# A change to a kernel

A Trainium2 kernel in Tile. Each change is traced through the code before it is run; then its result is given, and at the end why.

## The inputs

From the reference program:

~~~python
D_MODEL = 1024
BATCH = 1
SEQ = 512
DEPTH = 1
GRID_W = 64
CTX_LEN = 256
EPS = 1e-6
N_MOD = 6
SSD_EXPAND = 2
D_SSD = SSD_EXPAND * D_MODEL
SSD_HEADDIM = 64
SSD_HEADS = D_SSD // SSD_HEADDIM
SSD_GROUPS = 4
SSD_HPG = SSD_HEADS // SSD_GROUPS
SSD_STATE = 128
SSD_CONV = 3
SSD_CHUNK = 128
D_BC = SSD_GROUPS * SSD_STATE
D_XBC = D_SSD + 2 * D_BC
DT_MIN = 1e-3
DT_MAX = 1e-1
ATT_HEADS = 16
ATT_KV_HEADS = 4
ATT_GROUP = ATT_HEADS // ATT_KV_HEADS
ATT_HEADDIM = 64
WINDOW = 128
ATT_BLOCK = 128
D_Q = ATT_HEADS * ATT_HEADDIM
D_KV = ATT_KV_HEADS * ATT_HEADDIM
ROPE_BASE = 10000.0
D_FF = 2816
FFN_CONV = 3
N_BRANCH = 2
Z0 = 0
XBC0 = Z0 + D_SSD
DT0 = XBC0 + D_XBC
Q0 = DT0 + 2 * SSD_HEADS
K0 = Q0 + D_Q
V0 = K0 + D_KV
G0 = V0 + D_KV
D_IN = G0 + N_BRANCH * D_MODEL
DEPTH_2 = 4
N_MIXERS = 3
N_SGU_LAYERS = (DEPTH_2 + 2) // 3
N_RWKV_LAYERS = (DEPTH_2 + 1) // 3
N_MLA_LAYERS = DEPTH_2 // 3
RMS_EPS = 1e-6
SGU_WIDTH = 2 * D_MODEL
SGU_CHUNK = 128
SGU_GROUPS = 8
MLA_ROPE = 64
def setup_inputs(seed=0):
    out = dict(first_inputs(seed))
    for name, value in second_inputs(seed + 1).items():
        if name != "x":
            out[name + "_2"] = value
    return out
def setup_inputs(seed=0):
    import zlib
    import numpy as np
    out = dict(_drawn_inputs(seed))
    spreads = {}
    factors = {'ctx': 3.501,
     'b_mod': 4.769,
     'norm1_g': 3.985,
     'norm2_g': 3.273,
     'ssd_conv_b': 8.0,
     'ssd_d': 26.944,
     'ssd_norm_g': 6.044,
     'att_sink': 8.0,
     'ffn_conv_b': 8.0,
     'ctx_2': 4.617,
     'c_ctx_2': 2.815,
     'sgu_gain_2': 8.0,
     'sgu_b_s_2': 8.0,
     'rwkv_w_lora1_2': 4.47,
     'rwkv_w_lora2_2': 4.64,
     'rwkv_a0_2': 8.0,
     'rwkv_k_k_2': 8.0,
     'rwkv_k_a_2': 8.0,
     'rwkv_ln_gain_2': 8.0,
     'rwkv_ln_bias_2': 8.0,
     'mla_q_norm_2': 8.0,
     'mla_kv_norm_2': 8.0,
     'mla_w_uq_2': 3.778,
     'mla_qk_gain_q_2': 8.0,
     'mla_qk_gain_k_2': 8.0}
    for name, (base, spread) in spreads.items():
        noise = np.random.default_rng([zlib.crc32(name.encode()), seed]).standard_normal(out[name].shape)
        drawn = base * np.exp(spread * noise) if base else spread * noise
        out[name] = __import__('jax').numpy.asarray(drawn.astype(out[name].dtype))
    for name, factor in factors.items():
        out[name] = (out[name] * factor).astype(out[name].dtype)
    return out
~~~

## The kernel

This version passes the check below. Parts that the changes do not touch are left out, as marked.

~~~python
from contextlib import ExitStack
from itertools import chain
import numpy as np
import concourse.bass as bass
import concourse.tile as tile
from concourse import mybir
F32 = mybir.dt.float32
F32R = mybir.dt.float32r
BF16 = mybir.dt.bfloat16
AF = mybir.ActivationFunctionType
ALU = mybir.AluOpType
PSUM = bass.MemoryType.PSUM
DRAM = bass.MemoryType.DRAM
AX = mybir.AxisListType
P = 128
D = 1024
L = 512
LC = 256
# ... lines 19 to 25 left out
class Core:
# ... lines 27 to 54 left out
    def nm(self, s):
        self.uid += 1
        return f"{s}_{self.uid}"
# ... lines 58 to 88 left out
    def mod(self, wsrc, bias, conds, outs, mul=1.0, add=0.0, gain=None):
# ... lines 90 to 101 left out
        for acc, out in zip(accs, outs):
# ... lines 103 to 117 left out
            if gain is not None:
                nc.vector.tensor_tensor(out, out, gain, op=ALU.mult)
        yield
    def pump(self, n=1):
        while n > 0 and self.modq:
            try:
                next(self.modq[0][1])
                n -= 1
            except StopIteration:
                self.modq.pop(0)
# ... lines 128 to 130 left out
    def mod_pe(self, pool, wsrc, bias, conds, outs, add=0.0, gain=None):
        nc = self.nc
        pv = [self.pg.tile([P, L], F32, tag="g", name=self.nm("pmv")) for _ in range(2)]
        for k2 in range(0, KD, 2):
# ... lines 135 to 139 left out
            for k in range(2):
                for w in (hi, lo):
                    for j in range(2):
                        nc.tensor.matmul(pv[j][0:4, :], conds[:, k2 + k, :], w[:, k, j * L:(j + 1) * L],
                                         start=k2 + k == 0 and w is hi, stop=k2 + k == KD - 1 and w is lo)
# ... lines 145 to 150 left out
        for c, out in enumerate(outs):
            nc.vector.scalar_tensor_tensor(out, pt[:, :, c], add, bias, op0=ALU.add, op1=ALU.add)
            nc.vector.tensor_tensor(out, pt[:, :, 2 + c], out, op=ALU.add)
            if gain is not None:
                nc.vector.tensor_tensor(out, out, gain, op=ALU.mult)
    def ss_add(self, accs, b, k, pool, scale=1.0, eng=None, tag="t1"):
# ... lines 157 to 162 left out
        if k == KD - 1:
            accs.append(sq)
# ... lines 165 to 193 left out
    def norm_mod(self, blocks, n, s1, sh, pool, tag, keep=None, dst=None, rs=None):
        nc = self.nc
        if rs is None:
            rs = self.rms_rows(blocks, n, D, pool)
        out = []
        for fb in range(KD):
            t = pool.tile([P, n], F32, tag="t2", bufs=2, name=self.nm("nt"))
            nc.vector.scalar_tensor_tensor(t, blocks[fb], s1[:, fb:fb + 1], rs, op0=ALU.mult, op1=ALU.mult)
            if keep is not None:
                nc.scalar.activation(keep[fb], t, AF.Identity, bias=sh[:, fb:fb + 1])
                continue
            if dst is not None:
# ... lines 206 to 211 left out
            out.append((hi, lo))
        return out
    def gemm(self, ps, w, X, f0, n0=0, n=None, fw=P, k0=0, first=True, last=True):
        kt = w[0].shape[1]
        for k in range(kt):
            x = X[k0 + k]
            b = x if n is None else (x[0][:, n0:n0 + n], x[1][:, n0:n0 + n])
            mm = self.mm3(ps, (w[0][:, k, f0:f0 + fw], w[1][:, k, f0:f0 + fw]), b,
                          first and k == 0, last and k == kt - 1)
        return mm
# ... lines 222 to 225 left out
def sgu_values(K, pool, X, nt, wv, fcs, vs, ssq, outer=(), nv=8):
    nc = K.nc
    for fc in fcs:
        wt = [K.w(wv[fc, a], [P, 4, 256]) for a in range(2)]
        vt = pool.tile([P, nt, 256], F32, tag="v", bufs=nv, name=K.nm("v"))
        jobs = [range(nt)] if fc in outer else [(t,) for t in range(nt)]
        for ts in jobs:
# ... lines 233 to 242 left out
        vs.append(vt)
def sgu_rest(K, pool, x, n, X, vs, ssq, wuz, wout, gain, ws, bs, gate, done=None):
    nc = K.nc
    nt = n // P
    F = 2 * D
# ... lines 248 to 253 left out
    S = []
    for fb in range(16):
# ... lines 256 to 280 left out
        S.append((hi, lo))
        if fb % 4 == 3:
            q = fb // 4
            for o in range(4):
                w = K.w(wout[q, o], [P, 4, 256])
                for j in range(2):
                    fo = o * 2 + j
                    po = K.pg.tile([P, n], F32, tag="g", name=K.nm("po"))
                    K.gemm(po, w, S, j * P, k0=q * 4)
# ... lines 290 to 293 left out
T = L + LC
CH = 64
NS = T // CH
class Rwkv:
    def __init__(self, K, ctx, W):
        self.K, self.W, self.c_h = K, W, ExitStack()
        nc, tc = K.nc, K.tc
        self.keep = keep = ctx.enter_context(tc.tile_pool(name="rk", bufs=1, side="right"))
        for n in ("mu", "w0", "a0", "k_k", "k_a", "ln_gain", "ln_bias", "r_k", "bones2", "rmask"):
            t = keep.tile(list(W[n].shape), F32, name="r_" + n)
# ... lines 304 to 313 left out
        K, nc = self.K, self.K.nc
# ... lines 315 to 320 left out
    def run(self, ctx, ctx_shift, XD, xc_in, gates):
        K, W = self.K, self.W
# ... lines 323 to 325 left out
        FE = [[[dp.tile([P, NS, P], F32, name=f"fe{hp}_{d}{j}") for j in range(2)] for d in range(2)] for hp in range(8)]
        TD = [dp.tile([64, NS, 4, CH], F32, name=f"td{hp}") for hp in range(8)]
        RD = [dp.tile([P, T], F32, name=f"rd{hp}") for hp in range(8)]
        ZD = [dp.tile([P, T], F32, name=f"zd{hp}") for hp in range(8)]
        VT = [dp.tile([T, D], F32, name=f"vt{d}") for d in range(2)]
        KN = [[dp.tile([P, T], F32, name=f"{n}{hp}") for n in ("kd", "nk")] for hp in range(8)]
        XVZ = [[dp.tile([P, T + 1], F32, name=f"x{n}{k}") for k in range(KD)] for n in "vz"]
        gam = self.keep.tile([P, 16, NS], F32, name="gam")
        bon = self.keep.tile([P, 8, NS, 2], F32, name="bon")
        with ExitStack() as c1:
            xa = c1.enter_context(tc.tile_pool(name="rxa", bufs=1))
            K.open_w(c1, 2, 3)
            rf = c1.enter_context(tc.tile_pool(name="rf", bufs=1))
# ... lines 339 to 343 left out
            ri = c_i.enter_context(tc.tile_pool(name="ri", bufs=1, side="right"))
            K.pw = c_s.enter_context(tc.tile_pool(name="rpw", bufs=1, space=PSUM, side="right"))
            with ExitStack() as c2:
                K.open_ps(c2, 4, 3)
                K.pool_w = (0, 1, 2)
                rv, rd = (c2.enter_context(tc.tile_pool(name=n, bufs=1)) for n in ("rv", "rd"))
                late = _rwkv_features(K, xa, rf, rv, rd, ri, X, W, lo1, RD, KN, FE, TD, gam, bon, XVZ, ZD, VT)
        K.pool_w = (2,)
        c_o, c_xc = ExitStack(), ExitStack()
        ok = c_o.enter_context(tc.tile_pool(name="rko", bufs=1))
        O = [ok.tile([P, T], F32, name=f"ro{hp}") for hp in range(8)]
        pool = c_s.enter_context(tc.tile_pool(name="rs1", bufs=1))
        late_pool = c_s.enter_context(tc.tile_pool(name="rs2", bufs=1))
        psc = c_s.enter_context(tc.tile_pool(name="rsc", bufs=1, space=PSUM, side="right"))
        with ExitStack() as c2:
            pool0 = c2.enter_context(tc.tile_pool(name="rs0", bufs=1, side="right"))
            psp = c2.enter_context(tc.tile_pool(name="rsp", bufs=1, space=PSUM))
            scan = _rwkv_scan(K, (pool0, pool, late_pool), psc, psp, W, FE, TD, VT, ZD, O, gam, bon, late)
            next(scan)
        c_i.close()
        K.open_w(ctx, 2, 2, side="right")
        keep = c_xc.enter_context(tc.tile_pool(name="xc", bufs=1, side="right"))
# ... lines 366 to 368 left out
        with ExitStack() as c3:
            K.pg = c3.enter_context(tc.tile_pool(name="re", bufs=3, space=PSUM))
            pool = c3.enter_context(tc.tile_pool(name="ro", bufs=1, side="right"))
            parts = (xc, cgate, CT), (None, gate, LT)
            def gemms(fb):
# ... lines 374 to 376 left out
                def steps():
                    jobs = [(0, 0), (0, 1), (1, 0), (1, 1)]
                    if fb == 0:
                        jobs.remove((0, 1))
                        for k in range(KD):
                            for i, j in jobs:
                                mm = part(i, j, (k,))
                            yield mm
                        jobs, pss[1][0] = [(0, 1)], new(0)
                    for i, j in jobs:
                        yield part(i, j, range(KD))
                def part(i, j, ks):
                    w, sl = ws[j], parts[i][2]
                    for k in ks:
                        mm = K.mm3(pss[j][i], (w[0][:, k, :], w[1][:, k, :]), [x[:, sl] for x in X[k]], k == 0, k == KD - 1)
                    return mm
                return pss, steps()
            X = []
            for fb in range(8):
                if fb == 6:
                    pss, steps = gemms(0)
                    for _ in range(6):
                        mm = next(steps)
                    for rest in scan:
                        pass
                    with tc.issue_after(mm.ins):
# ... lines 403 to 407 left out
                X.append(tuple(pool.tile([P, T], F32R, name=K.nm("ox")) for _ in range(2)))
                K.split(*X[fb], O[fb], fb)
# ... lines 410 to 416 left out
            for fb in range(8):
                if fb % 2 == 0:
                    if fb:
                        pss, steps = gemms(fb)
                    for _ in steps:
                        pass
# ... lines 423 to 434 left out
def _rwkv_proj(K, X, wsrc, l0=LC + 1, last=False):
    pc = K.pg.tile([P, LC], F32, tag="g", name=K.nm("pc"))
    pl = K.pg.tile([P, L], F32, tag="g", name=K.nm("pl"))
    for a in range(2):
        w = K.w(wsrc[a], [P, 4, P])
        K.gemm(pc, w, X, 0, 0, LC, k0=4 * a, first=a == 0, last=a == 1)
        mm = K.gemm(pl, w, X, 0, l0, L, k0=4 * a, first=a == 0, last=a == 1)
    return (pc, pl, mm) if last else (pc, pl)
def _rwkv_project(K, ctx, xa, fp, h, xx, ctx_shift, W, KN, XVZ):
# ... lines 444 to 447 left out
    ALL, XC, XL = slice(0, T + 1), slice(0, LC), slice(LC + 1, T + 1)
# ... lines 449 to 466 left out
    def lora(i, fn):
        X = [variant(4 + i, k, pool) for k in range(KD)]
# ... lines 469 to 482 left out
    XK = [variant(1, k, xa, (XL,)) for k in range(KD)]
    lo1 = [[xa.tile([P, T], F32R, name=f"lo{i}{d}") for d in range(2)] for i in range(2)]
    steps = side()
    def chain(hp, k):
        nc.sync.dma_start(KN[hp][0], k)
        sq = temp("th", "sq")
        nc.scalar.activation(sq, k, AF.Square, scale=nkk_v[:, hp:hp + 1])
        ps = K.pm.tile([P, 12], F32, tag="m", name=K.nm("pkk"))
        for t in range(6):
            nc.tensor.matmul(ps[:, 2 * t:2 * t + 2], sq[:, t * P:(t + 1) * P], W["bones2"], start=True, stop=True)
        rs = K.rs_small(ps, 12, 1.0, 1e-12)
        nc.scalar.activation(sq.rearrange("p (c o) -> p c o", o=64), rs.rearrange("p (c o) -> p c o", o=1).to_broadcast([P, 12, 64]), AF.Copy)
        return hp, k, sq
# ... lines 496 to 522 left out
    next(steps)
    K.pool_w = ()
    jobs = []
    for hp in range(NFIRST, 8):
        if ks:
            jobs = [chain(fb, k) for fb, k in enumerate(ks)]
            ks = ()
        pc, pl, mm = _rwkv_proj(K, XK, W["w_in"][1, hp], last=True)
        with tc.issue_after(mm.ins):
            for job in jobs:
                norm(*job)
        k = temp("ak", "k")
        with tc.high_priority():
            nc.scalar.activation(k[:, CT], pc, AF.Copy)
            nc.scalar.activation(k[:, LT], pl, AF.Copy)
            jobs = [chain(hp, k)]
# ... lines 539 to 541 left out
        if hp in (4, 5):
            next(steps)
    XR = [variant(0, k, xa) for k in range(KD)]
    next(steps)
    norm(*jobs[0])
    return XR, lo1
def _rwkv_features(K, xa, fp, rv, rd, ipool, X, W, lo1, RD, KN, FE, TD, gam, bon, XVZ, ZD, VT):
# ... lines 549 to 570 left out
    def inputs(hp):
        out = []
        for n, src in zip(("k", "nkk", "r"), (*KN[hp], RD[hp])):
            out.append(pool.tile([P, T], F32, tag=n, bufs=1 if n == "k" else 2, name=K.nm(n)))
# ... lines 575 to 579 left out
    def copies(o, ps, d=0):
        for sl, p in ps:
            if (sl is CT) == (d == 0):
# ... lines 583 to 591 left out
    def values(fb):
        ps = list(product(2, fb))
        for d in range(2):
            o = out("pvf")
            copies(o, ps, d)
            for q in range(2):
# ... lines 598 to 602 left out
                nc.sync.dma_start(VT[d][q * 384:(q + 1) * 384, fb * P:(fb + 1) * P].rearrange("(t p) f -> p t f", p=P), v)
    def gates(hp):
# ... lines 605 to 608 left out
        nc.sync.dma_start(ZD[hp], o)
    def load(src):
        X.clear()
        for k in range(KD):
# ... lines 613 to 618 left out
            X.append((hi, lo))
    def fill():
        for fn, src in zip((receptance, values, gates), (None, *XVZ)):
            if src:
                load(src)
            for fb in range(8):
                yield fn(fb)
    def direction(hp, d, k, r, nkk, l2):
# ... lines 627 to 641 left out
        B, KK = slice(d * CH, d * CH + CH), slice(CH - d * CH, P - d * CH)
# ... lines 643 to 664 left out
        for q, n in ((0, 8), (8, 4)):
            pM = K.pm.tile([P, n, CH], F32, tag="m", name=K.nm("pM"))
            for c in range(n):
                for h in range(2):
                    rows = slice(h * 64, h * 64 + 64)
                    mm = nc.tensor.matmul(pM[rows, c, :], bk[rows, q + c, B], ra[rows, q + c, 64:128], start=True, stop=True)
# ... lines 671 to 688 left out
        return mt[1], a, (mm, last)
    def bonus(hp, r, aks):
# ... lines 691 to 696 left out
            nc.tensor.matmul(pb[0:64, c, :], kds[:, c * CH:(c + 1) * CH], W["bones2"], start=True, stop=True)
        nc.vector.tensor_copy(bon[64:128, hp], pb[0:64])
    def inverses(hp):
        while done and done[0][0] <= hp:
            p = done.pop(0)[1]
            yield from inverse(p)
    def inverse(p):
        return _rwkv_inverse(K, ipool, mts[p], TL[p], TV[p], tt, TD[p])
    def diagonal(i):
        return _rwkv_diagonal(K, ipool, MD, TL, TV, i)
    mts, done = {}, []
    filler = fill()
    next(filler)
    nxt = inputs(0)
    for hp in range(8):
        k, nkk, r = nxt
        l2 = K.w(W["lora2"][hp], [P, 4, P])
        for d in range(2):
            oth = slice(64 - d * 64, 128 - d * 64)
            nc.gpsimd.memset(l2[1].bitcast(F32)[oth].rearrange("p (i d) f -> p i d f", d=2)[:, :, d, :], 0.0)
        next(filler, None)
        if hp < 7:
            nxt = inputs(hp + 1)
        next(filler, None)
        with K.tc.high_priority(PRIO):
            d0 = direction(hp, 0, k, r, nkk, l2)
        with K.tc.issue_after(d0[2][0].ins), K.tc.issue_after(d0[2][1].ins):
            for _ in inverses(hp):
                pass
        next(filler, None)
        with K.tc.high_priority(PRIO):
            d1 = direction(hp, 1, k, r, nkk, l2)
            mts[hp], aks, _ = zip(d0, d1)
            bonus(hp, r, aks)
        if 0 < hp < 4:
            for _ in diagonal(hp - 1):
# ... lines 733 to 739 stand in the diff
def _rwkv_diagonal(K, pool, MD, TL, TV, i):
    nc = K.nc
    lm = pool.tile([P, 32, 32], F32, tag="lm", bufs=1, name=K.nm("lm"))
    nc.sync.dma_start(lm, MD.rearrange("p b c d h s t -> (p b c d h) s t")[i * P:(i + 1) * P])
    lw = pool.tile([P, 32, 32], F32, tag="lw", bufs=1, name=K.nm("lw"))
    nc.gpsimd.memset(lw, 0.0)
    nc.gpsimd.memset(lw.rearrange("l s t -> l (s t)")[:, ::33], 1.0)
    for u in range(31, 0, -1):
        tm = pool.tile([P, 16, 17], F32, tag="tm", bufs=2, name=K.nm("tm"))
        tv = tm.rearrange("l a b -> l (a b)")[:, 0:u * (32 - u)].rearrange("l (a b) -> l a b", a=u)
# ... lines 750 to 756 stand in the diff
    u0 = i * P
    while u0 < (i + 1) * P:
        hp, u = divmod(u0, 96)
        n = min(96 - u, (i + 1) * P - u0)
        l0 = u0 - i * P
        nc.sync.dma_start(TL[hp][u:u + n], lw[l0:l0 + n])
        if u < 48:
            m = min(48 - u, n)
            nc.scalar.dma_start(TV[hp][u:u + m], lt[l0:l0 + m])
        u0 += n
    yield
def _rwkv_inverse(K, pool, mts, tl, tv, tt, td):
    nc = K.nc
    for b in range(2):
        nc.sync.dma_start(tt[32 * b:32 * b + 32, :, :, 32 * b:32 * b + 32].rearrange("s c u t -> s (c u) t"),
                          tl[48 * b:48 * b + 48].rearrange("u s t -> s u t"))
    v1 = pool.tile([P, NS, 2, 32], F32, tag="v1", bufs=1, name=K.nm("v1"))
# ... lines 774 to 779 stand in the diff
            pq = K.pw.tile([P, 6, 2, 32], F32, tag="w", name=K.nm("pq"))
            for c in range(6):
                for d in range(2):
                    nc.tensor.matmul(pq[32:64, c, d, :], mts[d][rows, q + c, :], v1[rows, q + c, d, :], start=True, stop=True)
            qs = v1[:, 6 * h:6 * h + 6]
            nc.scalar.activation(qs[32:64], pq[32:64], AF.Copy)
            yield
            pw = K.pw.tile([P, 6, 2, 32], F32, tag="w", name=K.nm("pw"))
            for c in range(6):
                for d in range(2):
                    nc.tensor.matmul(pw[0:32, c, d, :], qs[32:64, c, d, :], tt[32:64, q + c, d * 2 + h, 32:64], start=True, stop=True)
            nc.scalar.activation(tt[0:32, q:q + 6, h::2, 32:64], pw[0:32], AF.Copy)
            yield
    nc.sync.dma_start(td, tt)
def _rwkv_scan(K, pools, psum, psp, W, FE, TD, VT, ZD, O, gam, bon, late):
    nc = K.nc
    pool = pools[1]
    mk = W["rmask"].rearrange("p d (o t) -> p d o t", o=1).to_broadcast([P, 2, 2, P])
    ysv, own = {}, {}
    ZR, VR = (slice(0, 64), slice(64, 128)), (slice(64, 128), slice(0, 64))
    HR = ZR
    def operands(n, q):
        if (n % 2, q) not in own:
            pool = pools[n % 2]
            new = lambda n, *shape: pool.tile([P, 4, 2, *shape], F32, name=K.nm(n))
            ar, zv, td, bk = new("ar", 2, P), new("zv", 2, CH), new("td", 2, CH), new("bk", P)
            for h in range(2):
                nc.gpsimd.memset(ar[HR[1 - h], :, :, h, :], 0.0)
            for d in range(2):
                nc.gpsimd.memset(zv[ZR[d], :, d], 0.0)
                nc.gpsimd.memset(td[ZR[d], :, d], 0.0)
            own[n % 2, q] = ar, zv, td, bk
        return own[n % 2, q]
    def prepare(n, q, hp, seg, out):
        st = slice(seg * 4, seg * 4 + 4)
# ... lines 815 to 821 stand in the diff
                nc.sync.dma_start(ar[HR[h], :, d, h, :], FE[hp][d][0][HR[h], st])
        for d in range(2):
            nc.sync.dma_start(td[VR[d], :, d], TD[hp][:, st, 2 * d:2 * d + 2])
            v = VT[d][seg * 256:seg * 256 + 256, hp * P:(hp + 1) * P].rearrange("(i p) f -> p i f", p=CH)
            nc.sync.dma_start(zv[VR[d], :, d].rearrange("p i h v -> p i (h v)"), v)
        yield
        for d in range(2):
            ks = pools[1].tile([P, 4, P], F32, tag="ks", bufs=2, name=K.nm("ks"))
            pb = psp.tile([P, 4, P], F32, tag="pb", name=K.nm("pb"))
            gc = gam[:, hp * 2 + d, seg * 4:seg * 4 + 4].rearrange("p (c o) -> p c o", o=1)
            nc.gpsimd.tensor_tensor(ks, kb[:, :, d, :], gc.to_broadcast([P, 4, P]), op=ALU.mult)
# ... lines 833 to 848 stand in the diff
        c2 = psum.tile([P, 8, CH], F32, tag="c2", bufs=2, name=K.nm("c2"))
        px, pS, pz, py = c1[:, 0:2], c1[:, 2:4], (c2[:, 0:2], c1[:, 4:6]), c2[:, 2:4]
        for h in range(2):
            for d in range(2):
                nc.tensor.matmul(px[VR[d], h, :], aq[:, d, h, 64:128], zv[:, i, d, h, :], start=True, stop=False)
            for d in range(2):
# ... lines 855 to 865 stand in the diff
        S2 = pool.tile([P, 2, CH], F32, tag="S", bufs=4, name=K.nm("S"))
# ... lines 867 to 892 stand in the diff
            if i == 0:
                tiles[q] = tiles.pop((hp, seg))
                if seg == 0:
                    states[q] = pool.tile([P, 2, CH], F32, tag="S", bufs=4, name=K.nm("S"))
                    nc.gpsimd.memset(states[q], 0.0)
# ... lines 898 to 929 stand in the diff
    m = 2 * sum(r[-1] for r in runs)
    yv = pool.tile([P, m, CH], F32, tag="y", bufs=2, name=K.nm("y"))
    z = pool.tile([P, m * 32], F32, tag="oz", bufs=2, name=K.nm("oz"))
    y3, vo = yv[R], yv[V]
    y = y3.rearrange("p (i h) v -> p i h v", h=2)
    mn, va, rs = (K.sm.tile([P, 8], F32, tag=n, name=K.nm(n))[R, 0:m] for n in ("mn", "va", "vr"))
    def bc(ap):
        return ap.rearrange("p (a o) -> p a o", o=1).to_broadcast([64, m, CH])
    j, at = 0, []
    for y0, y1, c, i, n in runs:
        ts, js = slice((c + i) * CH, (c + i + n) * CH), slice(j, j + n)
        at.append((ts, slice(j * CH, (j + n) * CH), slice(c + i, c + i + n), slice(2 * j, 2 * (j + n))))
        nc.sync.dma_start(vo[:, 2 * j:2 * (j + n)].rearrange("p (i h) v -> p i (h v)", h=2),
                          VT[0][ts, hp * P:(hp + 1) * P].rearrange("(i p) f -> p i f", p=CH))
        nc.sync.dma_start(z[:, at[-1][1]], ZD[hp][:, ts])
        nc.scalar.activation(y[:, js], y1[V, ::-1][:, i:i + n], AF.Copy)
        nc.vector.tensor_tensor(y[:, js], y0[R, i:i + n], y[:, js], op=ALU.add)
        j += n
    nc.vector.reduce_sum(mn, y3, axis=AX.X)
    nc.vector.tensor_scalar(mn, mn, 1.0 / CH, None, op0=ALU.mult)
    eng.tensor_tensor(y3, y3, bc(mn), op=ALU.subtract)
    sq = pool.tile([P, m, CH], F32, tag="ysq", bufs=1, name=K.nm("ysq"))
    nc.scalar.activation(sq[R], y3, AF.Square)
    nc.vector.reduce_sum(va, sq[R], axis=AX.X)
    nc.vector.tensor_scalar(va, va, 1.0 / CH, 64e-5, op0=ALU.mult, op1=ALU.add)
    nc.gpsimd.tensor_tensor(rs, va, K.mhalf[R, :m], op=ALU.pow)
    eng.tensor_tensor(y3, y3, bc(rs), op=ALU.mult)
# ... lines 957 to 962 stand in the diff
    b = pool.tile([P, m * 32], F32, tag="ob", bufs=2, name=K.nm("ob"))
    b3 = b.rearrange("p (i t) -> p i t", t=CH)
    nc.scalar.activation(b3, pt[:, :, 1], AF.Identity, bias=W["ln_bias"][:, hp:hp + 1])
    nc.vector.scalar_tensor_tensor(b3, pt[:, :, 0], W["ln_gain"][:, hp:hp + 1], b3, op0=ALU.mult, op1=ALU.add)
    for ts, js, _, _ in at:
        eng.tensor_tensor(O[hp][:, ts], b[:, js], z[:, js], op=ALU.mult)
NGATES = 12
def mla(K, x, xc, rows, c_xc, mods, W):
    nc, tc = K.nc, K.tc
    (scl, scc), (shl, shc), (gate,) = mods
    dp = K.dram
    ZD = [dp.tile([P, L], F32, name=f"mz{h}") for h in range(16)]
    OD = [dp.tile([P, L], F32, name=f"mo{h}") for h in range(16)]
    with ExitStack() as cx:
        keep = cx.enter_context(tc.tile_pool(name="mk", bufs=1))
        kr = [keep.tile([P, T], F32R, name=f"kr{n}") for n in "hab"]
        for hh in range(2):
            nc.gpsimd.memset(kr[1 + hh][64 - hh * 64:128 - hh * 64].bitcast(F32), 0.0)
        ssr = keep.tile([P, 6], F32, name="ssr")
        c_in = ExitStack()
        def rope(pool, dst_f, src):
            sw = pool.tile([P, L], F32, tag="sw", bufs=1, name=K.nm("sw"))
            for r0 in (0, 64):
                nc.scalar.activation(sw[r0:r0 + 32], src[r0 + 32:r0 + 64], AF.Copy)
                nc.scalar.activation(sw[r0 + 32:r0 + 64], src[r0:r0 + 32], AF.Copy)
            nc.gpsimd.tensor_tensor(sw, sw, sinT, op=ALU.mult)
            nc.vector.tensor_tensor(dst_f, src, cosT, op=ALU.mult)
            nc.vector.tensor_tensor(dst_f, dst_f, sw, op=ALU.add)
        with ExitStack() as c1:
            K.open_ps(c1)
            c_a, c_z, made, vpool = ExitStack(), ExitStack(), {}, []
            pool = c_a.enter_context(tc.tile_pool(name="ma", bufs=1))
            XC = K.norm_mod(xc, LC, scc, shc, pool, "c", rs=K.rows(rows[0], 2))
            c_xc.close()
            inp = c_in.enter_context(tc.tile_pool(name="mi", bufs=1, side="right"))
            kvn = [(inp.tile([P, T], F32R, name=f"kvh{i}"), inp.tile([P, T], F32R, name=f"kvl{i}")) for i in range(2)]
            cqn = [(inp.tile([P, L], F32R, name=f"cqh{i}"), inp.tile([P, L], F32R, name=f"cql{i}")) for i in range(6)]
# ... lines 1000 to 1005 left out
            XL = [tuple(zp.tile([P, L], F32R, name=f"xl{i}{k}") for i in range(2)) for k in range(KD)]
# ... lines 1007 to 1015 left out
            for X, sl in ((XC, CT), (XL, LT)):
                ps = [K.pg.tile([P, sl.stop - sl.start], F32, tag="g", name=K.nm("pkv")) for _ in ws]
                for _ in zip(*(K.gemm_steps(p, w, X) for p, w in zip(ps, ws))):
                    pass
# ... lines 1020 to 1050 left out
            def gates(hs):
                for h in hs:
# ... lines 1053 to 1058 left out
                    nc.scalar.dma_start(ZD[h], z)
# ... lines 1060 to 1065 left out
            for h in range(NGATES, 16):
                if h >= 12:
                    next(make)
                gates((h,))
            c_z.close()
        if True:
            K.open_ps(c2, 2, 1)
            pool = c2.enter_context(tc.tile_pool(name="mv", bufs=1))
            vpool.append(pool)
            psum = c2.enter_context(tc.tile_pool(name="mhp", bufs=1, space=PSUM))
            last = iter(())
            for h in range(16):
                while h not in made:
                    next(make)
                Ps = []
                ops = made.pop(h)
                if h == 15:
                    c_in.close()
                    po = c_in.enter_context(tc.tile_pool(name="mo", bufs=1, side="right"))
                    OD[14:] = [tuple(po.tile([P, L], F32R, name=f"oe{i}{j}") for j in range(2)) for i in range(2)]
                    first = mla_out(K, po, OD[:8], W["w_out"], 0, x, gate)
                for _ in _mla_scores(K, pool, psum, h, ops, kr, Ps):
                    next(last, None)
                    if h + 1 not in made:
                        next(make, None)
                    next(last, None)
                for _ in last:
                    pass
                if h == 15:
                    for _ in first:
                        pass
                last = _mla_values(K, pool, psum, h, ops, Ps, ZD, OD)
            for _ in last:
                pass
# ... lines 1100 to 1109 left out
def mla_out(K, pool, src, wdram, a, x, gate):
    nc = K.nc
    X = []
    for i, s in enumerate(src):
# ... lines 1114 to 1118 left out
        X.append(s)
# ... lines 1120 to 1124 left out
def _mla_heads(K, pool, vpool, tmp, W, cqn, kvn, ssr, rope, made):
    nc = K.nc
    SC = 192.0 ** -0.5
    for hp in range(8):
# ... lines 1129 to 1139 left out
        for q, n in ((qp, "qp"), (qrf, "qr")):
            S = [pool.tile([P, L], F32R, tag=f"{n}{hh}", bufs=2, name=K.nm(n)) for hh in range(2)]
            for hh in range(2):
                rows, oth = slice(hh * 64, hh * 64 + 64), slice(64 - hh * 64, 128 - hh * 64)
                nc.scalar.activation(S[hh][rows], q[rows], AF.Copy)
                nc.vector.tensor_tensor(S[hh][oth], q[rows], S[hh][rows].bitcast(F32), op=ALU.subtract)
            QR.append(S)
# ... lines 1147 to 1209 left out
def _mla_scores(K, pool, psum, h, operands, kr, Ps):
    nc = K.nc
    qnx, qp, qr, knx, vx, rqs, rqn, rkb = operands
    for t in range(4):
# ... lines 1214 to 1230 left out
        Ps.append(sc)
        yield
def _mla_values(K, pool, psum, h, operands, Ps, ZD, OD):
# ... lines 1234 to 1236 left out
    nc.sync.dma_start(z, ZD[h])
# ... lines 1238 to 1256 left out
def attention(K, XL, XC, W, GD, AD, steps):
    nc, tc = K.nc, K.tc
    with ExitStack() as cx:
        pool = cx.enter_context(tc.tile_pool(name="at", bufs=1))
# ... lines 1261 to 1314 left out
        def fill():
            def queries(blk):
                w = K.w(W["w_q"][blk], [P, KD, P])
                pl = K.pg.tile([P, L], F32, tag="g", name=K.nm("pl"))
                yield from K.gemm_steps(pl, w, XL)
                q = rope(pl)
                S = []
                for hh in range(2):
                    rows, oth = slice(hh * 64, hh * 64 + 64), slice(64 - hh * 64, 128 - hh * 64)
                    s = pool.tile([P, L], F32R, tag=f"q{hh}", bufs=3, name=K.nm("qs"))
                    nc.scalar.activation(s[rows], q[rows], AF.Copy)
                    nc.vector.tensor_tensor(s[oth], q[rows], s[rows].bitcast(F32), op=ALU.subtract)
                    S.append(s)
                made[blk] = S
            def gates(i):
                w = K.w(W["w_g"][i], [P, KD, P])
                pl = K.pg.tile([P, L], F32, tag="g", name=K.nm("pl"))
                yield from K.gemm_steps(pl, w, XL)
                g = pool.tile([P, L], F32, tag="gt", bufs=1, name=K.nm("gt"))
                nc.scalar.activation(g, pl, AF.Tanh, scale=0.5)
                nc.gpsimd.tensor_scalar(g, g, 1.0, None, op0=ALU.add)
                nc.sync.dma_start(GD[i], g)
            yield from queries(0)
            yield from queries(1)
            for blk in range(8):
                yield from gates(2 * blk)
                yield from gates(2 * blk + 1)
                if blk < 6:
                    yield from queries(blk + 2)
        def scores(blk, hh, Ps, nbs, rds):
# ... lines 1345 to 1347 left out
            for t in range(4):
# ... lines 1349 to 1369 left out
                Ps.append(pr)
                yield
        def values(blk, hh, Ps, nbs, rds):
# ... lines 1373 to 1375 left out
            def product(kt, c0, n, ph, pl):
                jobs = [(po[:, c0:c0 + n], v[:, kt, kv, :], ph), (po[0:64, c0:c0 + n], v[:, kt, kv, 0:64], pl)]
                for j, (o, a, b) in enumerate(jobs[::-1] if kt == 1 else jobs):
# ... lines 1379 to 1383 left out
            todo = None
            for kt in (0, 2, 3, 4, 5, 1):
# ... lines 1386 to 1396 left out
                if todo:
                    product(*todo)
                todo = (kt, ts[0] * P, n, ph, pl)
                yield
            product(*todo)
# ... lines 1402 to 1410 left out
        def first(gen, n=400):
            while True:
                with tc.high_priority(n):
                    try:
                        next(gen)
# ... lines 1416 to 1419 left out
        filler = fill()
        last = iter(())
        side = steps(lambda shape, name: pool.tile(shape, F32, name=name))
        while 1 not in made:
            next(filler)
        with tc.manual_schedule(engines={mybir.EngineType.PE}):
            for blk in range(8):
                for hh in range(2):
# ... lines 1428 to 1430 left out
                    for t, _ in enumerate(first(scores(blk, hh, Ps, nbs, rds))):
                        next(filler, None)
                        next(last, None)
                        next(filler, None)
                        next(last, None)
                        next(side if (2 * blk + hh) % 2 or t == 3 else filler, None)
                        if t < 2:
                            next(filler, None)
                    for _ in last:
                        pass
                    last = first(values(blk, hh, Ps, nbs, rds))
            for _ in filler:
                next(last, None)
            for _ in side:
                next(last, None)
            for _ in last:
                pass
def ssd_steps(K, XL, XC, W, keep, tmp, S):
# ... lines 1449 to 1467 left out
    S.update(cw=cw, cb=cb, ng=ng, db=db, mk=mk, dtT=dtT, dd=dd, laT=laT, ex=ex, wd=wd)
# ... lines 1469 to 1524 left out
def ssd(K, XL, XC, W, V, YD, ssy, last):
    nc, tc = K.nc, K.tc
    with ExitStack() as cx:
# ... lines 1528 to 1531 left out
        for _ in _ssd_project(K, pool, XL, XC, W, V, 0, cur):
            pass
        for g in range(4):
            nxt, zs = {}, []
            fill = _chain(_ssd_gate(K, pool, XL, W, g, zs), _ssd_project(K, pool, XL, XC, W, V, g + 1, nxt) if g < 3 else last)
            y = pool.tile([P, 4, L], F32, tag="y", bufs=1, name=K.nm("y"))
            for _ in _ssd_scan(K, pool, psum, V, g, cur, y):
                next(fill, None)
            for _ in fill:
                pass
# ... lines 1542 to 1546 left out
def _ssd_project(K, pool, XL, XC, W, V, g, out):
# ... lines 1548 to 1564 left out
    for j in range(6):
        fb = (g * 4 + j) if j < 4 else (16 + g if j == 4 else 20 + g)
        w = K.w(W["w_xbc"][fb], [P, KD, P])
        for X, n, nt in ((XC, LC, 2), (XL, L, 4)):
            if j == 5 and X is XC:
# ... lines 1570 to 1576 left out
            s = BF if (j == 4 and X is XL) else u
# ... lines 1578 to 1581 left out
            if j == 4:
                dst = BTc if X is XC else BTl
            else:
                dst = (xTc if X is XC else xTl)[:, :, j * P:(j + 1) * P]
            nc.scalar.activation(dst, pt, AF.Copy)
        yield
def _ssd_gate(K, pool, XL, W, g, zs):
    nc = K.nc
    for j in range(4):
# ... lines 1591 to 1596 left out
        zs.append(z)
        yield
def _ssd_scan(K, pool, psum, V, g, A, y):
# ... lines 1600 to 1607 left out
    def states(t, d, S):
# ... lines 1609 to 1613 left out
        S2 = pool.tile([P, 8, CH], F32, tag=f"S{d}", bufs=2, name=K.nm("S"))
        if S is None:
            nc.scalar.activation(S2, p, AF.Copy)
        else:
            nc.gpsimd.tensor_tensor(S2, S, bc(ex[:, t, 128 + o:136 + o]), op=ALU.mult)
            nc.vector.tensor_tensor(S2, S2, p, op=ALU.add)
        return S2
    def off(t, d, S):
        o = d * 32 + g * 8
        p = psum.tile([P, 8, CH], F32, tag="s", name=K.nm("pof"))
        nc.tensor.matmul(p, CF[:, (t - 2) * P:(t - 1) * P], S, start=True, stop=True)
# ... lines 1625 to 1627 left out
    Sf = states(1, 0, states(0, 0, None))
    Sb = states(0, 1, states(1, 1, None))
    yield
    for c in range(4):
# ... lines 1632 to 1638 left out
        nc.vector.tensor_tensor_reduce(junk, cbs, K.ident, 1.0, 0.0, ALU.mult, ALU.add, accum_out=cbd)
# ... lines 1640 to 1670 left out
        if c < 3:
            Sf = states(t, 0, Sf)
    for c in range(3, -1, -1):
# ... lines 1674 to 1677 left out
        if c > 0:
            Sb = states(t, 1, Sb)
# ... lines 1680 to 1697 left out
class Mixer:
    def __init__(self, K, W, YD, AD, GD, ssy):
        self.K, self.W, self.YD, self.AD, self.GD, self.ssy, self.cx = K, W, YD, AD, GD, ssy, ExitStack()
    def load(self, pool, srcs):
        K = self.K
        X = []
        for i, s in enumerate(srcs):
            o = pool.tile([P, L], F32, tag="oin", bufs=2, name=K.nm("oin"))
            K.nc.sync.dma_start(o, s)
            X.append(self.pair(pool, i))
# ... lines 1708 to 1713 left out
        K = self.K
        K.pump_every = 1
# ... lines 1716 to 1719 left out
    def att(self, fb):
        K, nc = self.K, self.K.nc
# ... lines 1722 to 1726 left out
        self.MA.append(ga)
    def run(self, x, gate):
        K, W, MA = self.K, self.W, self.MA
# ... lines 1730 to 1738 left out
        for fb in range(NEARLY_ATT, 8):
            for _ in self.att(fb):
                pass
        M = []
        for fb in range(8):
# ... lines 1744 to 1746 left out
            py = K.pg.tile([P, L], F32, tag="g", name=K.nm("py"))
            for a in range(2):
                K.gemm(py, K.w(W["w_o_ssd"][fb, a], [P, KD, P]), XY, 0, k0=a * KD, first=a == 0, last=a == 1)
            nc.vector.tensor_tensor(gs, py, gs, op=ALU.mult)
            nc.gpsimd.tensor_tensor(gs, MA[fb], gs, op=ALU.add)
            M.append(self.pair(self.pool, fb))
            K.split(*M[fb], gs, fb)
        acc = [pool.tile([P, L], F32, tag="gs", bufs=2, name="mss")]
        K.pump_from = K.n_w + 8
# ... lines 1756 to 1764 left out
def ffn(K, x, r, s1, sh, gate, g, W, side):
    nc, tc = K.nc, K.tc
    with ExitStack() as cx:
# ... lines 1768 to 1774 left out
        X = K.norm_mod(x, L, s1, sh, pool, "f", rs=K.rows(r, 4))
        for half in range(2):
            S = []
            for j in range(11):
# ... lines 1779 to 1781 left out
                if half == j == 0:
                    for _ in zip(*[K.gemm_steps(p, w, X) for p, w in zip(ps, ws)]):
                        pass
# ... lines 1785 to 1788 left out
                for ab, (p, fb) in enumerate(zip(ps, fbs)):
# ... lines 1790 to 1793 left out
                    us.append(u)
# ... lines 1795 to 1801 left out
                S.append((hi, lo))
# ... lines 1803 to 1805 left out
            for fb in range(8):
                p = K.pg.tile([P, L], F32, tag="g", name=K.nm("pd"))
                K.gemm(p, K.w(W["w_down"][half, fb, :, 0:6, :], [P, 6, P]), S, 0, k0=0, first=True, last=False)
                mm = K.gemm(p, K.w(W["w_down"][half, fb, :, 6:11, :], [P, 5, P]), S, 0, k0=6, first=False, last=True)
# ... lines 1810 to 1821 left out
    return rf, f, mm
# ... lines 1823 to 1830 left out
def layout(i):
# ... lines 1832 to 1873 left out
    o["R_lora1"] = np.stack([split_cols(np.concatenate(list(rw(n)), 1), 4, P)[0] for n in ("w_lora1", "a_lora1")])
# ... lines 1875 to 1905 left out
def network(ctx, tc, A, out):
    nc = tc.nc
    K = Core(ctx, tc, A)
# ... lines 1909 to 1920 left out
    NG = vp.tile([P, 3, KD], F32, name="ngs")
    nc.sync.dma_start(NG, A["ng"])
    V = {}
    def add(j, key, conds, **kw):
        V[key] = [vp.tile([P, KD], F32, name=f"v_{key}_{n}") for n in range(len(conds))]
        K.modq.append((key, K.mod(A["mw"][j], MB[:, j], conds, V[key], **kw)))
# ... lines 1927 to 1950 left out
    with ExitStack() as c1:
        K.open_w(c1, 2, 3)
        K.mp = mod_stack.enter_context(tc.tile_pool(name="mp", bufs=1, side="right"))
        c_x = ExitStack()
        xx = c_x.enter_context(tc.tile_pool(name="bx", bufs=1, side="right"))
        XC = [tuple(xx.tile([P, LC], F32R, name=f"xc{h}{k}") for h in "hl") for k in range(8)]
        XL = [tuple(xx.tile([P, L], F32R, name=f"xl{h}{k}") for h in "hl") for k in range(8)]
# ... lines 1958 to 1976 left out
        def steps(tmp):
            return ssd_steps(K, XL, XC, sub("S"), sk, tmp, VS)
# ... lines 1979 to 1982 left out
        with ExitStack() as c2:
# ... lines 1984 to 1986 left out
            ssd(K, XL, XC, sub("S"), VS, YD, ssy, M.attention_part(c_x))
# ... lines 1988 to 1991 left out
    K.pump_every = 1
# ... lines 1993 to 1997 left out
    XC = [tuple(cp.tile([P, LC], F32R, name=f"cx{h}{k}") for h in "hl") for k in range(KD)]
    def ctx_norm(pool):
        xs = []
        for k in range(KD):
            xs.append(pool.tile([P, LC], F32, tag="xci", bufs=8, name=K.nm("xci")))
# ... lines 2003 to 2006 left out
    with ExitStack() as c1:
        K.open_ps(c1)
        K.need("gt2")
        K.pool_w = (0, 2)
        rf, f, mm = ffn(K, x, r, V["sc2"][0], V["sh2"][0], V["gt2"][0], NG[:, 2], sub("F"), ctx_norm)
        K.need("gt_3")
    mod_stack.close()
    K.pool_w = (2,)
# ... lines 2015 to 2022 left out
    W = sub("G0")
# ... lines 2024 to 2028 left out
    with ExitStack() as c1:
        K.open_ps(c1)
        pool = c1.enter_context(tc.tile_pool(name="sg00", bufs=1))
        with tc.issue_after(mm.ins):
            sgu_values(K, cp, XC, 2, W["wv"], range(1), vc, ssc, nv=NEARLY)
        rs = K.rows(f, 4)
        with tc.issue_after(K.last_row.ins):
            sgu_values(K, cp, XC, 2, W["wv"], range(1, NEARLY), vc, ssc, nv=NEARLY)
        X = K.norm_mod(x, L, sg, V["sh_0"][0], pool, "X", rs=rs)
        prf = K.rows(rf, 4)
        with tc.issue_after(K.last_lo.ins):
# ... lines 2040 to 2072 left out
    with ExitStack() as c1:
        W = sub("L")
        wp = c1.enter_context(tc.tile_pool(name="lv", bufs=1))
        for n in ("q_norm", "kv_norm", "gqn", "gkn", "gqr", "gkr"):
            t = wp.tile(list(W[n].shape), F32, name="l_" + n)
# ... lines 2078 to 2080 left out
    W = sub("G1")
    with ExitStack() as c1:
# ... lines 2083 to 2085 left out
        X = K.norm_mod(x, L, V["sc_3"][0], V["sh_3"][0], pool, "X", rs=K.rows(row, 4))
# ... lines 2087 to 2104 left out
~~~

## The check

Each version is built for the chip and then run in the instruction-level simulator with its race detector on. The run must end, and the outputs must be finite and agree with the reference within bounds. A version can fail by a data race, a semaphore race, a deadlock, NaN or inf, wrong values, a read of memory that it has not written, or a refusal by the build. The simulator fills memory that was never written with NaN and refuses most reads of bytes that still belong to an earlier tile. Tile gives a tile its slot at its first write; tiles of one tag take their slots in the order in which the code first writes them, while other ready work may be reordered; a deadlock over slots is found when the kernel is built.

## Change 1, to the kernel above

~~~diff
--- before.py
+++ after.py
@@ -733,7 +733,7 @@
                 pass
             done.extend((hp + LAG, p) for p in ((hp - 1,) if hp < 3 else (hp - 1, hp)))
     c_f.close()
-    return chain(diagonal(3), diagonal(4), inverse(4), inverse(5), diagonal(5), (None,) * 2, inverse(6), inverse(7))
+    return chain(diagonal(3), diagonal(4), (None,) * 2, inverse(4), inverse(5), diagonal(5), (None,) * 4, inverse(6), inverse(7))
 NTEMP = 4
 PRIO = 70
 LAG = 1
@@ -750,7 +750,7 @@
         nc.vector.tensor_tensor(tv, lm[:, 0:u, u:u + 1].to_broadcast([P, u, 32 - u]),
                                 lw[:, u:u + 1, u:32].to_broadcast([P, u, 32 - u]), op=ALU.mult)
         nc.vector.tensor_tensor(lw[:, 0:u, u:32], lw[:, 0:u, u:32], tv, op=ALU.add)
-        if u % 4 == 0:
+        if u % 8 == 0:
             yield
     lt = lm
     nc.scalar.activation(lt.rearrange("l t s -> l s t"), lw, AF.Copy)
@@ -774,6 +774,8 @@
     for h in range(2):
         nc.sync.dma_start(v1[h * 64:h * 64 + 32].rearrange("t c d s -> t (c d) s"),
                           tv.rearrange("(c h) t s -> h t c s", h=2)[h])
+    yield
+    yield
     for q in (0, 6):
         for h in range(2):
             rows = slice(h * 64, h * 64 + 32)
@@ -815,7 +817,7 @@
         ar, zv, td, bk = operands(n, q)
         aqs = []
         out[hp, seg] = ar, aqs, zv, td, bk
-        kb = pools[n % 2].tile([P, 4, 2, P], F32, tag="kb", bufs=1, name=K.nm("kb"))
+        kb = pool.tile([P, 4, 2, P], F32, tag="kb", bufs=2, name=K.nm("kb"))
         for d in range(2):
             nc.sync.dma_start(kb[:, :, d, :], FE[hp][d][1][:, st])
             for h in range(2):
@@ -833,16 +835,16 @@
             for i in range(4):
                 nc.tensor.transpose(pb[:, i, :], ks[:, i, :], K.ident)
             nc.scalar.activation(bk[:, :, d, :], pb, AF.Copy)
-        yield
+            yield
         for i in range(4):
             pgm = psp.tile([P, 2, 2, P], F32, tag="pgm", bufs=2, name=K.nm("pgm"))
             for d in range(2):
                 nc.tensor.matmul(pgm[:, d], kb[:, i, d, :], ar[:, i, d], start=True, stop=True)
             aqs.append(pool.tile([P, 2, 2, P], F32, tag="aq", bufs=10, name=K.nm("aq")))
             nc.vector.tensor_tensor(aqs[i], pgm, mk, op=ALU.mult)
-            if i % 2:
-                yield
-    def chunk(hp, seg, i, tiles, S, y):
+            yield
+    def chunk(hp, seg, i, tiles, states, q, y):
+        S = states[q]
         ar, aqs, zv, td, bk = tiles
         aq = aqs[i]
         c1 = psum.tile([P, 8, CH], F32, tag="c1", bufs=2, name=K.nm("c1"))
@@ -855,11 +857,13 @@
                 nc.tensor.matmul(px[VR[d], h, :], ar[:, i, d, h, 64:128], S[:, d, :], start=False, stop=True)
         x = pool.tile([P, 2, CH], F32, tag="xs", bufs=2, name=K.nm("xs"))
         nc.scalar.activation(x, px, AF.Copy)
+        yield
         for h in range(2):
             for d in range(2):
                 nc.tensor.matmul(pz[d][ZR[d], h, :], td[:, i, d, h, :], x[:, h, :], start=True, stop=True)
         nc.scalar.activation(zv[ZR[0], i, 0], pz[0][ZR[0]], AF.Copy)
         nc.vector.tensor_copy(zv[ZR[1], i, 1], pz[1][ZR[1]])
+        yield
         for d in range(2):
             for h in range(2):
                 nc.tensor.matmul(pS[HR[h], d, :], bk[:, i, d, h * 64:h * 64 + 64], zv[:, i, d, h, :], start=True, stop=True)
@@ -867,26 +871,25 @@
         for d in range(2):
             gc = gam[:, hp * 2 + d, seg * 4 + i:seg * 4 + i + 1]
             nc.vector.scalar_tensor_tensor(S2[:, d, :], S[:, d, :], gc, pS[:, d, :], op0=ALU.mult, op1=ALU.add)
+        states[q] = S2
+        yield
         for h in range(2):
             for d in range(2):
                 nc.tensor.matmul(py[ZR[d], h, :], ar[:, i, d, h, 0:64], S[:, d, :], start=True, stop=False)
             for d in range(2):
-                mm = nc.tensor.matmul(py[ZR[d], h, :], aq[:, d, h, 0:64], zv[:, i, d, h, :], start=False, stop=True)
+                nc.tensor.matmul(py[ZR[d], h, :], aq[:, d, h, 0:64], zv[:, i, d, h, :], start=False, stop=True)
         if i % 2:
             nc.vector.tensor_copy(y[:, i], py)
         else:
             nc.scalar.activation(y[:, i], py, AF.Copy)
-        return mm, S2
-    outs, tiles, ys, states, ahead = [], {}, {}, {}, [iter(()), iter(())]
-    todo = [[(hp, seg) for hp in range(q, 8, 2) for seg in range(3)] for q in range(2)]
-    for q in range(2):
-        for _ in prepare(0, q, *todo[q][0], tiles):
-            pass
-    for step in range(4 * 12 + 2):
-        if step == 46:
-            yield
+        yield
+    def advance(gen):
+        with K.tc.high_priority():
+            next(gen, None)
+    def step(s, ahead):
+        gens, jobs = [], []
         for q in range(2):
-            n, i = divmod(step - 2 * q, 4)
+            n, i = divmod(s - 2 * q, 4)
             if not 0 <= n < 12:
                 continue
             hp, seg = todo[q][n]
@@ -898,32 +901,68 @@
                 ys[q] = pool.tile([P, 4, 2, CH], F32, tag="ys", bufs=6, name=K.nm("ys"))
                 if n < 11:
                     ahead[q] = prepare(n + 1, q, *todo[q][n + 1], tiles)
-            with K.tc.high_priority():
-                mm, states[q] = chunk(hp, seg, i, tiles[q], states[q], ys[q])
-            if step:
-                with K.tc.issue_after(mm.ins):
-                    next(late, None)
-            next(ahead[q], None)
-            if outs and q:
-                outs.pop(0)()
+                    next(ahead[q])
             y = ys[q]
-            jobs = []
+            gens.append(chunk(hp, seg, i, tiles[q], states, q, y))
             if n == 11 and i == 2:
-                jobs = [[(ysv[hp], y, 4, 1, 3)], [(y, ysv[hp], 8, 0, 3)]]
+                jobs += [(hp, [(ysv[hp], y, 4, 1, 3)]), (hp, [(y, ysv[hp], 8, 0, 3)])]
             if i == 3:
-                for _ in ahead[q]:
-                    pass
                 if seg == 0:
-                    jobs = [[(y, y, 0, 0, 4)]]
+                    jobs.append((hp, [(y, y, 0, 0, 4)]))
                 elif seg == 1:
                     ysv[hp] = y
                 elif n == 11:
-                    jobs = [[(ysv[hp], y, 4, 0, 1), (y, ysv[hp], 8, 3, 1)]]
+                    jobs.append((hp, [(ysv[hp], y, 4, 0, 1), (y, ysv[hp], 8, 3, 1)]))
                 else:
-                    jobs = [[(ysv[hp], y, 4, 0, 4)], [(y, ysv[hp], 8, 0, 4)]]
-            for runs in jobs:
-                outs.append(lambda a=(hp, runs): _rwkv_out(K, pools[2], W, *a, VT, ZD, O, bon, nc.vector if n == 11 else nc.gpsimd))
-    yield outs
+                    jobs += [(hp, [(ysv[hp], y, 4, 0, 4)]), (hp, [(y, ysv[hp], 8, 0, 4)])]
+        def fill(q):
+            if (s - 2 * q) % 4:
+                next(ahead[q], None)
+        a, b = gens[0], gens[-1]
+        advance(a)
+        fill(0)
+        if a is not b:
+            advance(b)
+        fill(1)
+        advance(a)
+        next(late, None)
+        if a is not b:
+            advance(b)
+        fill(0)
+        advance(a)
+        fill(1)
+        advance(a)
+        next(late, None)
+        if a is not b:
+            advance(b)
+            advance(b)
+        if ends and ends[0][0] <= s:
+            next(ends.pop(0)[1], None)
+        outs.extend(jobs)
+    def output(job):
+        hp, runs = job
+        return _rwkv_out(K, pools[2], W, hp, runs, VT, ZD, O, bon, nc.vector if hp in (todo[0][-1][0], todo[1][-1][0]) and runs[0][2] else nc.gpsimd)
+    outs, ends, tiles, ys, states, ahead = [], [], {}, {}, {}, [iter(()), iter(())]
+    todo = [[(hp, seg) for hp in range(q, 8, 2) for seg in range(3)] for q in range(2)]
+    for q in range(2):
+        for _ in prepare(0, q, *todo[q][0], tiles):
+            pass
+    with K.tc.manual_schedule(engines={mybir.EngineType.PE}):
+        for s in range(46):
+            step(s, ahead)
+            if outs and len(ends) < 2:
+                ends.append((s + 3, output(outs.pop(0))))
+                next(ends[-1][1])
+        for _, gen in ends:
+            next(gen, None)
+        ends.clear()
+    yield
+    for s in range(46, 50):
+        step(s, ahead)
+        if outs:
+            for _ in output(outs.pop(0)):
+                pass
+    yield [lambda job=job: list(output(job)) for job in outs]
 def _rwkv_out(K, pool, W, hp, runs, VT, ZD, O, bon, eng):
     nc = K.nc
     R, V = slice(0, 64), slice(64, 128)
@@ -957,6 +996,7 @@
     for _, _, cs, ms in at:
         b2 = bon[V, hp, cs].rearrange("p c (h o) -> p (c h) o", o=1)
         nc.gpsimd.tensor_tensor(vo[:, ms], vo[:, ms], b2.to_broadcast([64, b2.shape[1], CH]), op=ALU.mult)
+    yield
     pt = K.pw.tile([P, m // 2, 2, CH], F32, tag="w", name=K.nm("pt"))
     for i in range(m // 2):
         nc.tensor.transpose(pt[:, i].rearrange("p a t -> p (a t)"), yv[:, 2 * i:2 * i + 2].rearrange("p h v -> p (h v)"), K.ident)
~~~

### Trace

1. The diff, hunk by hunk.
- `_rwkv_features` return: `(None,) * 2` is placed before `inverse(4)`, and `(None,) * 4` before `inverse(6)`.
- `_rwkv_diagonal`: yields at `u % 8` instead of `u % 4`.
- `_rwkv_inverse`: two yields follow the v1 DMAs.
- `prepare`: kb becomes `pool` (rs1), tag kb, bufs=2. It yields per d and per i.
- `chunk`: becomes a generator with four yields. It stores `states[q]` itself.
- Loop: `step` interleaves two chunks, `fill` and `late`, under `manual_schedule` for PE. Outputs go through `ends`.
- `_rwkv_out`: yields before `pt` (K.pw, tag w).

2. Does `late` end before `c_i.close()` frees pool ri? A diagonal yields at u=24, 16, 8 and at the end: 4. An inverse yields 2, then 2·2·2=8: 10. The sum is 4+4+2+10+10+4+4+10+10=58, so call 59 issues the last `nc.sync.dma_start(td, tt)`. `step` calls `next(late, None)` twice, so steps 0 to 45 give 92 calls. `late` runs out at step 29, and nothing from ri is left for steps 46 to 49.

3. Is TD[hp] written in code before `prepare` reads it? hp 4 on q=0 is n=6, prepared at s=20 after 40 late calls; `inverse(4)` issues its store on call 4+4+2+10+1=21. hp 5 is prepared at s=22 after 44 calls, against call 31. hp 6 is n=9, at s=32 after 64 calls, against call 49. hp 7 is at s=34 after 68, against 59. TL[4] needs rows 384 to 479, from diagonal 3; TL[5] needs 480 to 575, from 3 and 4; TL[6] and TL[7] end with diagonal 5, which the chain puts before `inverse(6)`. Every read of TD finds its writer already traced.

4. The loop `for _ in ahead[q]: pass` is gone. Is `prepare` complete when its tiles are popped? It now yields once after the DMAs, twice for d and four times for i: 7. The call at i==0 makes 1. `fill(q)` acts when `(s - 2 * q) % 4` is nonzero, twice in each of i=1,2,3: 6. At the seventh call `aqs` holds four tiles. For q=0, n=1: s=0 gives the DMAs, s=1 both d, s=2 aq0 and aq1, s=3 aq2 and aq3; the pop comes at s=4. For q=1, n=11: start at s=42, done at s=45, pop at s=46. At s=1, `ahead[1]` is an empty iterator, which is harmless. After the seventh yield only StopIteration follows, so no psp or rs0 tile is touched after the first yield of the scan. Chunks n=11 use parity 1, which lives in rs1.

5. Does every chunk run to its end? `a` is advanced 4 times and `b` 1+1+2=4 times. At s=0,1 and s=48,49 `a is b`, and the four advances of `a` suffice. `S = states[q]` runs at the first advance, after the memset for seg 0. `states[q] = S2` is set at the third; py still uses local `S`, so it takes the old state as before.

6. PE is now in code order. Could a slot wait point to a later reader?
- kb, 2 slots: order q0(n), q1(n), q0(n+1). q0(n+1) starts at s=4n, while q0(n) was last read at s=4n-1. q1(n+1) starts at 4n+2, while q1(n) was last read at 4n+1.
- aq, 10 slots: q0(n+1) takes those of q1(n-1) i=2,3 (read by s=4n and 4n+1) and q0(n) i=0,1, with new writes at s=4n+2 and 4n+3. All reads are earlier.
- S, 4 slots: at s=14 the order is memset q1, S2a, S2b. Even if S2b took the slot of Sa13, which py of `a` reads in the fourth advance of `a`, the third advance of `b` comes after that. At s=12, S2b takes a slot which has no reader left. At S2a13, even Sb11 has been read for the last time, by `b` at s=12.
- xs, c1, c2, 2 slots each: a(s), b(s), a(s+1); all readers of a(s) lie within step s.
No wait goes forward.

7. Do the accumulation groups break under interleaving? c1 is 8·64·4=2048 bytes, one bank, and so is c2. The Trainium skill's PSUM page says that `first_mm` clears bits over the bank and the quadrants written. px opens and closes in one advance; pz and pS come after it; py opens and closes in the fourth. `a` and `b` hold different slots, so no foreign start falls in an open group. Row halves 0 to 63 and 64 to 127 are whole quadrants.

8. Outputs in flight: y and oz have 2 slots, and `len(ends) < 2` caps the open generators at two. The pop runs the second half to its end before another starts. Jobs around the peak: s=11 makes two, started at 11 and 12 and popped at 14 and 15; s=13 makes two, started at 14 and 15; the seg 0 jobs of s=15 and 17 start at 17 and 18. ys has 6 slots, tile k first written at s=2k. Tile 2 is last read by the job started at 12, and its reuse is tile 8 at s=16; tile 3 is last read by the job started at 15, before tile 9 at s=18. The last job before 46 starts at s=41, so `ends.clear()` drops no work.

9. Does K.pw, tag w, deadlock between `pt` and the late pq/pw? Each tile's matmuls and its copy out lie within one piece between yields, and `_rwkv_out` yields before pt is made. pt is at most 4·2·64·4=2048 bytes. Nothing holds the slot across a yield.

10. Tail: s=46 makes 2 jobs, 47 makes 1, 48 makes 2, 49 makes 1. Four run, and two are yielded as lambdas whose `list(output(job))` drains the generator. Each run reads chunks already written: at i==2 the y chunks 0,1,2, at i==3 chunk 3. `eng` is Vector for hp 6 and 7 with c of 4 or 8, else gpsimd; its printed operands y3, b, z and O are in SBUF, legal for both. The consumer at lines 403 to 407 is left out; `rest` still gets a list of callables last.

11. Space: kb is 4·2·128·4=4096 bytes. rs0 loses it and rs1 gains it, so the scan's sum is unchanged. After rs0 closes, rs1 keeps 4 KiB more beside rko and beside rk, xc and ro, whose full contents are left out. That total cannot be formed.

12. Weighing: call counts, slot orders, TD order and pool closes all agree. The riskiest new access is the pop of `aqs` without the old drain, closed by `if (s - 2 * q) % 4:` with 1+6=7 calls. What remains is the 4 KiB in rs1 and the left-out consumer. A pass is forecast.

Verdict before the run: it passes the check (chance of passing: 80 in 100).

### Result

The version passed the check. It also gave the right result on a Trainium2 chip.

## Why change 1 passed

A near version deadlocked:

~~~text
DeadlockException: Deadlock detected!
Tile kb_4704_24339 (needed by I-24340, InstDMACopy from kernel.py::822) is waiting for a slot of tag 'kb' of pool 'rs1' (bufs=1); all of that tag's slots are held by kb_4652_24128.
Tile kb_4810_24853 (needed by I-24854, InstDMACopy from kernel.py::822) is waiting for a slot of tag 'kb' of pool 'rs0' (bufs=1); all of that tag's slots are held by kb_4773_24645.
Tile y_4914_25568 (needed by I-25573, InstDMACopy from kernel.py::981) is waiting for a slot of tag 'y' of pool 'rs2' (bufs=2); all of that tag's slots are held by y_4766_24625, y_4803_24833.
[cut]
~~~

From that version to this one:

~~~diff
--- before.py
+++ after.py
@@ -818,5 +818,5 @@
         aqs = []
         out[hp, seg] = ar, aqs, zv, td, bk
-        kb = pools[n % 2].tile([P, 4, 2, P], F32, tag="kb", bufs=1, name=K.nm("kb"))
+        kb = pool.tile([P, 4, 2, P], F32, tag="kb", bufs=2, name=K.nm("kb"))
         for d in range(2):
             nc.sync.dma_start(kb[:, :, d, :], FE[hp][d][1][:, st])
~~~

`kb` could most easily have broken. `prepare(n + 1, q, ...)` starts at s=4n for q=0 and s=4n+2 for q=1. At s=4n+3 the code order is: `fill(0)` traces q0's i=2 matmuls, `fill(1)` traces q1's first transposes, and the next `fill(0)` traces q0's i=3 matmuls, which still read q0's `kb`. `K.tc.manual_schedule(engines={mybir.EngineType.PE})` keeps PE in code order.

The near version keys `kb` by `pools[n % 2]` with bufs=1. Both q of one n then share one slot. q1's `kb` DMA needs q0's i=3 matmuls finished. Those stand behind q1's transposes on PE, which need `ks`, made from q1's `kb`. That is a cycle. The message fits: `kb` tiles wait in `rs1` and `rs0`, each slot held by one `kb`. The q and n of each id are not printed, so the pairing is likely; the `y` wait in `rs2` is likely downstream.

`pool.tile(..., tag="kb", bufs=2, ...)` gives q0(n+1) the slot of q0(n), last read at s=4n-1, and q1(n+1) that of q1(n), last read at 4n+1. The deciding rule is that a tile's slot waits for its old tile's readers; the message shows `kb` tiles waiting for slots held by an earlier `kb`. The old kernel had the bufs=1 line too, but no `manual_schedule` here, and at s=4n+3 it traced q0's i=2 and i=3 matmuls before q1's transposes, so even its code order did not form this cycle.

The trace in hindsight. The forecast was right. Step 6 decided it: its `kb` bullet gives starts 4n and 4n+2 against last reads 4n-1 and 4n+1, and these recount correctly. It did not work out the cycle that the old parity pools would form, and step 12 named the pop of `aqs` as the riskiest access instead of `kb`.

Step 8 is false in "The last job before 46 starts at s=41": the jobs made at s=39 and s=41 start at 41 and 42 and are popped at 44 and 45. `ends` is still empty at 46, so its conclusion holds.

Step 11 rested on left-out pool contents; the passing build settles that the space fits. The run also settles the consumer of the callables named in step 12.

To carry over. When an engine is put in manual code order and two interleaved generators share a tag, list first writes and last reads in trace order, and check that no slot's last read stands behind work on that engine that needs the tile waiting for the slot.
